# A change to a kernel

A Trainium2 kernel in raw Bass. Each change is traced through the code before it is run; then its result is given, and at the end why.

## The inputs

From the reference program:

~~~python
D_MODEL = 1024
BATCH = 1
SEQ = 256
DEPTH = 2
HEAD_DIM = 64
GRID_W = 64
Q_BLOCK = 128
EPS = 1e-6
NEG_BIG = -1e30
F_MIN = 1e-6
A_HEADS = 6
A_KV_HEADS = 2
ROPE_THETA = 10000.0
B_HEADS = 4
B_KEY_DIM = 64
B_CHUNK = 64
C_HEADS = 6
C_KV_HEADS = 2
C_BRANCHES = ((128, 1), (512, 4), (2048, 16))
D_FF = 2816
CONV_W = 3
A_W = A_HEADS * HEAD_DIM
B_W = B_HEADS * HEAD_DIM
B_K = B_HEADS * B_KEY_DIM
C_W = C_HEADS * HEAD_DIM
MIX_W = A_W + B_W + C_W
SPLITS = (A_W, A_KV_HEADS * HEAD_DIM, A_KV_HEADS * HEAD_DIM,
          B_K, B_K, B_K, B_W, B_W,
          C_W, C_KV_HEADS * HEAD_DIM, C_KV_HEADS * HEAD_DIM)
IN_W = sum(SPLITS)
CONV_CH = 512
CONV_K = 3
FOX_HEADS = 8
FOX_WIDTH = FOX_HEADS * HEAD_DIM
EVEN_IN = 3 * CONV_CH + 3 * FOX_WIDTH + FOX_HEADS
NSA_GROUPS = 4
NSA_HPG = 4
NSA_HEADS = NSA_GROUPS * NSA_HPG
NSA_WIDTH = NSA_HEADS * HEAD_DIM
NSA_KV = NSA_GROUPS * HEAD_DIM
CMP_LEN = 32
CMP_STRIDE = 16
SLC_LEN = 64
SLC_TOPN = 16
WINDOW = 512
SLC_QCHUNK = 16
def setup_inputs(seed=0):
    out = dict(first_inputs(seed))
    for name, value in second_inputs(seed + 1).items():
        if name != "x":
            out[name + "_2"] = value
    return out
def setup_inputs(seed=0):
    import zlib
    import numpy as np
    out = dict(_drawn_inputs(seed))
    spreads = {}
    factors = {'norm_g': 4.089,
     'a_q_norm': 8.0,
     'a_k_norm': 8.0,
     'b_out_norm': 8.0,
     'c_q_norm': 8.0,
     'c_k_norm': 8.0,
     'conv_b': 5.767,
     'ada_b_2': 5.015,
     'norm_g_2': 2.739,
     'even_q_g_2': 56.248,
     'even_k_g_2': 56.525,
     'odd_b_gate_2': 64.0,
     'odd_q_g_2': 47.817,
     'odd_k_g_2': 43.206,
     'odd_cmp_pos_2': 50.295,
     'rel_table_2': 26.28,
     'even_b_f_2': 30.912,
     'odd_cmp_w1_2': 3.312,
     'odd_cmp_w2_2': 2.738,
     'peer_w_q_2': 3.102,
     'peer_keys_2': 3.149,
     'peer_u_2': 3.807,
     'peer_v_2': 3.122}
    for name, (base, spread) in spreads.items():
        noise = np.random.default_rng([zlib.crc32(name.encode()), seed]).standard_normal(out[name].shape)
        drawn = base * np.exp(spread * noise) if base else spread * noise
        out[name] = jnp.asarray(drawn.astype(out[name].dtype))
    for name, factor in factors.items():
        out[name] = (out[name] * factor).astype(out[name].dtype)
    return out
~~~

## The kernel

This version passes the check below. Parts that the changes do not touch are left out, as marked.

~~~python
import math
from contextlib import ExitStack
import numpy as np
import concourse.bass as bass
from concourse import mybir
F32 = mybir.dt.float32
BF16 = mybir.dt.bfloat16
U32 = mybir.dt.uint32
ALU = mybir.AluOpType
ACT = mybir.ActivationFunctionType
AX = mybir.AxisListType
P = 128
D = 1024
T = 256
HD = 64
DC = D // P
TT = T // P
DEPTH = 2
# ... lines 19 to 21 left out
FF = 2816
FC = FF // P
# ... lines 24 to 26 left out
RING = 8
ADA_RING = 4
ADA = 6 * DC
N_CMP, CMP_LEN, CMP_STRIDE = 15, 32, 16
NSA_H, REL_BUCKETS, REL_MAX = 16, 32, 128
PH, NK, TOPK = 8, 128, 16
U_IN, U_OUT, U_UP, U_DOWN = 22, DC, 2 * FC, FC
# ... lines 34 to 40 left out
FOX_ORDER = (6, 7, 8, 9, 12, 0, 1, 2, 3, 4, 5, 10, 11)
# ... lines 42 to 44 left out
HB = PH // 2
SETS = ((0, 64), (64, 32))
NS = sum(n for _, n in SETS)
ND = T - NS
# ... lines 49 to 51 left out
GATES = ND // 4
GPG = GATES // (NG // 2)
def columns():
    at, n = {}, 0
# ... lines 56 to 66 left out
        at[name] = n
        n += k
    return at, n
COL, N_COL = columns()
# ... lines 71 to 142 left out
    A = np.asarray
# ... lines 144 to 146 left out
    xT = g["x"][0].T.reshape(DC, P, T).transpose(1, 0, 2)
# ... lines 148 to 184 left out
    order = [(2 * gg + hh) * 4 + j for gg in range(2) for j in range(4) for hh in range(2)]
# ... lines 186 to 192 left out
        cut = np.split(w, np.cumsum([384, 128, 128, 256, 256, 256, 256, 256, 384, 128]), 1)
# ... lines 194 to 202 left out
        order = [h for p in range(3) for h in (p, p + 3)] + [6, 7, 8, 9] + [10 + h for p in range(3) for h in (p, p + 3)]
# ... lines 204 to 209 left out
        blocks = g["w_down"][l].reshape(FC, P, DC, P).transpose(2, 0, 1, 3).reshape(FC, 8, P, P)
# ... lines 211 to 257 left out
def build(nc, io, out):
    ctx = ExitStack()
    with ctx:
        sb = lambda name, shape, dt=F32: ctx.enter_context(nc.sbuf_tensor(name, shape, dt))
        sems = {}
        def sem(name):
            if name not in sems:
                sems[name] = ctx.enter_context(nc.semaphore(name))
            return sems[name]
        ring = sb("ring", [P, RING, DC, P])
        xT = sb("xT", [P, DC, T])
        hT = sb("hT", [P, DC, T])
# ... lines 270 to 272 left out
        mod = sb("mod", [P, 2 * DEPTH, 6, DC])
        gscale = sb("gscale", [P, 2 * DEPTH, 2, DC])
        std = sb("std", [P, T])
        rstd = sb("rstd", [P, T])
        epsc = sb("epsc", [P, 1])
# ... lines 278 to 295 left out
        ident, ones, blk, rot = const("ident"), const("ones"), const("blk"), const("rot")
        cos, sin, iota, half, lvl = const("cos"), const("sin"), const("iota"), const("half"), const("lvl")
# ... lines 298 to 310 left out
        mixT = place(DC, T)
        sq = place(DC, T)
# ... lines 313 to 337 left out
        zT = place(FC, T)
# ... lines 339 to 361 left out
        bias = place(NSA_H, T)
# ... lines 363 to 409 left out
        HALF = NK // 2
# ... lines 411 to 418 left out
        lev = [ctx.enter_context(nc.psum_tensor(f"lev{i}", [P, 1024], F32)) for i in range(2)]
# ... lines 420 to 422 left out
        S = lambda u: lev[0][:, 512 * (u % 2):512 * (u % 2) + 512].rearrange("p (h k) -> p h k", h=2)
        PTb = lambda u: lev[1][:, 512 * (u % 2):512 * (u % 2) + 512].rearrange("p (h c q) -> p h c q", h=2, c=2)
        job = {}
        NATT = 12
# ... lines 427 to 434 stand in the diff
            plan(("statC", l), 2)
            plan(("rot", l), 2)
            plan(("in", l), 2, 9)
            plan(("ob", l), 1)
# ... lines 439 to 456 stand in the diff
                plan(("ps", 0), 1, k - 1)
        plan(("ps", 0), 5, 3)
        plan(("norm", 6), 1)
        beside = {3: [("kc", 1, 0), ("vc", 2, 0)], 4: [("statK", 1, 0)], 6: [("statN", 4, 0)], 8: [("statN", 2, 4)],
                  10: [("cs", 2, 0)], 9: [("ct", 1, 0)]}
        for k in NSA_ORDER:
            plan(("cmp",) if k == "w1" else ("nin",), 2 if k == "w1" else 1, 0 if k == "w1" else k)
# ... lines 464 to 471 stand in the diff
                plan(("ps", 1), 1, k - 1)
        plan(("ps", 1), 5, 3)
        bank_of = lambda *j: banks[job[j] % 4]
        filled = lambda *j: (sem(f"filled{job[j] % 4}"), job[j] // 4 + 1)
        freed = lambda *j: (sem(f"freed{job[j] % 4}"), job[j] // 4 + 1)
# ... lines 477 to 494 left out
        def nsa_units():
            us = []
            for c in range(8):
                g2, j = c // 4, c % 4
                for t in range(TT):
                    for br in range(2):
                        at = (8 * g2 + j) * 3 + 1 + br
                        us.append(Unit(rawQ[:, c, t * P:(t + 1) * P], kzN[:, br, g2], vN[:, br, g2],
# ... lines 503 to 505 left out
                                       first=br == 0, last=br == 1))
# ... lines 507 to 510 left out
        all_units = [un for l in range(DEPTH) for un in units_of(l)] + fox_units() + nsa_units()
        biased = [un.bias is not None for un in all_units]
        def scores_read(u):
# ... lines 514 to 526 stand in the diff
        ex = ctx.enter_context(nc.Block())
        def counter(eng, chain):
            n = {}
            def seq(ins, signal=chain, value=None):
                if value is None:
                    n[signal] = n.get(signal, 0) + 1
                    ins.then_inc(sem(signal), 1)
                    eng.wait_ge(sem(signal), n[signal])
                else:
                    ins.then_inc(signal, 1)
                    eng.wait_ge(signal, value)
            return seq
        @ex.sync
        def _(sp):
# ... lines 541 to 555 left out
                    sp.wait_ge(sem("units_used"), u - RING + 1)
# ... lines 557 to 559 left out
            sp.dma_start(xT[:, :, :], io["xT_in"]).then_inc(sem("x_in"), 16)
            sp.dma_start(consts[:, 0:FIRST], io["consts"][:, 0:FIRST]).then_inc(sem("ones_in"), 16)
            load_ada(12)
            for l in range(DEPTH):
                turns = iter(ADA_TURNS[l][1:])
                for k in range(U_LAYER):
# ... lines 566 to 576 left out
                    at = k - (U_IN + U_OUT)
# ... lines 578 to 589 left out
                            sp.wait_ge(sem("units_used"), g * RING + (base + k - RING + 1))
# ... lines 591 to 600 left out
            for k in range(U_NSA + U_PQ):
                load_unit(io["stream_nsa"][k], B_NSA + k)
                if k == 6:
                    sp.wait_ge(sem("sums_y"), 1)
                    sp.dma_start(bias.rearrange("p h k -> p (h k)"), io["rel"]).then_inc(sem("rel_in"), 16)
                    sp.dma_start(keysb[:, :], io["small"][:, 4 * P:6 * P]).then_inc(sem("keys_in"), 16)
            load_experts(1)
            for k in range(4):
                sp.wait_ge(sem("x_ready"), 4 * 7 + k + 1)
                sp.dma_start(out[:, 2 * k:2 * k + 2], xT[:, 2 * k:2 * k + 2]).then_inc(sem("out_written"), 16)
# ... lines 611 to 627 stand in the diff
                return ring[:, u % RING]
            def open_job(*j):
                if job[j] >= 4:
                    pe.wait_ge(freed(*j)[0], freed(*j)[1] - 1)
                return bank_of(*j)
            def norm_stat(o):
                b = open_job("norm", o, 0)
                for c in range(DC):
# ... lines 636 to 641 stand in the diff
                    for sv in before.get(c, ()):
                        pe.wait_ge(*sv)
                    if first:
                        pe.wait_ge(sem("h_ready"), h0 + c + 1)
                    mm(b[:, k * T:(k + 1) * T], w[:, c], src[:, c], i == 0, i == DC - 1,
                       signal if i == DC - 1 else None)
# ... lines 648 to 659 left out
            def level(l, k):
# ... lines 661 to 663 left out
                if l > 0 and k < 2:
                    pe.wait_ge(sem("pt_ready"), l * NATT)
# ... lines 666 to 671 left out
                for h in range(4):
                    for t in range(TT):
                        s = 1 - t if k == 0 else t
                        mm(out_[:, h, t], kk[:, h, s * P:(s + 1) * P], qq[:, h, t * P:(t + 1) * P],
                           signal=sem("lev_filled") if h == 3 and t == 1 else None)
            def attention(name, us, u0, beside={}):
                n, jobs = len(us), 0
                for step in range(n + 4):
                    if step in beside:
                        beside[step]()
                    if step < n:
# ... lines 683 to 686 left out
                        for hh in range(2):
                            f = un.forget is not None
                            mm(S(u)[:, hh, 0:nk], un.q, un.kz[:, hh, 0:nk], stop=not f,
                               signal=sem("scores_filled") if hh and not f else None)
                            if f:
                                mm(S(u)[:, hh, 0:nk], sel8[:, un.forget[hh]], cum[:, 0:nk], start=False,
                                   signal=sem("scores_filled") if hh else None)
                    if 0 <= step - 3 < n:
# ... lines 695 to 699 left out
                        for hh in range(2):
                            for c in range(nc_):
                                ins = nc.tensor.transpose(PTb(u)[:, hh, c], pr[:, u % 4, hh, c * P:(c + 1) * P], ident)
                                if hh and c == nc_ - 1:
                                    ins.then_inc(sem("pt_filled"), 1)
                    if 0 <= step - 4 < n:
# ... lines 706 to 714 left out
                        for hh in range(2):
                            for c in range(nc_):
                                end = hh and c == nc_ - 1
                                mm(ob[:, 0:P], un.v[:, c, hh], pt[:, u % 2, hh, c],
                                   un.first and un.pre is None and hh + c == 0, bool(end) and un.last,
# ... lines 720 to 731 stand in the diff
                    if k in (8, 9):
                        tile_nat(b, 0, None)
                        tile_nat(b, 1, filled("in", l, k)[0])
# ... lines 735 to 752 left out
                def outputs_B():
                    pe.wait_ge(sem("lev_freed"), 9 * (l + 1))
                    b = open_job("ob", l, 0)
                    for cc in range(2):
                        for t in range(TT):
                            for i, (h, s, at) in enumerate([(2 * cc + k, t if dd else 1 - t, ATd if dd else ATo)
                                                            for k in range(2) for dd in range(2)]):
                                mm(b[:, cc * T + t * P:cc * T + (t + 1) * P], vB[:, s, h], at[:, h, t], i == 0, i == 3,
                                   filled("ob", l, 0)[0] if cc and t and i == 3 else None)
                attention(("att", l), units_of(l), l * NATT,
                          {2: outputs_B, NATT: lambda: stat("statB", l, 1, "sqB", l + 1),
# ... lines 764 to 780 stand in the diff
                            at = (2 * k + j) * FC + c
                            if at % 8 == 0:
                                w = next_unit()
                            if k == 0 and j == 0:
# ... lines 785 to 790 stand in the diff
                    pe.wait_ge(*freed("pq", p, k % 4))
                    b = open_job("ps", p, k)
                    for j in range(2):
# ... lines 794 to 802 stand in the diff
                for k in range(3, 8):
                    scores(k)
            def experts(p):
# ... lines 806 to 808 left out
                for c in range(DC):
                    ins = nc.tensor.transpose(lev[0][0:NS, c * P:(c + 1) * P], hT[:, c, 0:NS], ident)
                ins.then_inc(sem("xn_filled"), 1)
                def gates_of(half, g, k):
# ... lines 813 to 816 left out
                    for t in range(4):
                        for i in range(PARTS):
                            ins = nc.tensor.matmul(gate_banks[half][k % 2][:, t * 256:t * 256 + HALF], hot_r[:, k % 2, t],
                                                   hot_c[:, k % 2, t, i], start=i == 0, stop=i == PARTS - 1)
                    ins.then_inc(sem("gates_filled"), 1)
                gate_at = {k * RING // GPG: k for k in range(2 * GPG)}
                def inputs(g0, g1, gates, beside={}):
                    n = 2 if gates else 1
                    with pe.Fori(0, (g1 - g0) // n) as g:
                        for k in range(n * RING):
# ... lines 827 to 834 left out
                            for c in range(DC):
                                ins = nc.tensor.matmul(banks[k // 2 % 4][:, (k % 2) * ND:(k % 2 + 1) * ND],
                                                       ring[:, u % RING, c], hT[:, c, NS:T], start=c == 0, stop=c == DC - 1)
                                if c == 0:
                                    ins.then_inc(sem("units_used"), 1)
                                if c == DC - 1 and k % 2:
                                    ins.then_inc(sem("act_filled"), 1)
# ... lines 842 to 852 left out
                def turn_choices():
                    pe.wait_ge(sem("xn_staged"), 2 * (p + 1))
                    pe.wait_ge(sem("eid_ready"), 4 * (p + 1))
                    for t in range(TT):
# ... lines 857 to 859 left out
                        ins.then_inc(sem("chosen_filled"), 1)
# ... lines 861 to 872 left out
                def outputs(g0, g1, gates):
                    n = 2 if gates else 1
                    a = acts[:, g0 * RING:g1 * RING].rearrange("p (g k) t -> p g k t", k=n * RING)
                    with pe.Fori(0, (g1 - g0) // n) as g:
                        for k in range(n * RING):
# ... lines 878 to 881 left out
                            for c in range(DC):
                                ins = nc.tensor.matmul(lev[c // 4][:, (c % 4) * T + NS:(c % 4 + 1) * T], ring[:, u % RING, c],
                                                       a[:, bass.ds(g, 1), k], start=False, stop=True,
                                                       skip_group_check=True)
                                if c == 0:
                                    ins.then_inc(sem("units_used"), 1)
# ... lines 888 to 890 left out
                def add_rows(i):
                    t0, n = SETS[i]
                    pe.wait_ge(sem("rows_used"), p * NR + sum(SET_ROWS[:i + 1]))
                    for c in range(DC):
                        ins = nc.tensor.matmul(lev[c // 4][:, (c % 4) * T + t0:(c % 4) * T + t0 + n], ysum[i][:, c * P:(c + 1) * P],
                                               folds[:, t0:t0 + n], start=False, stop=True, skip_group_check=True)
                    return ins
                add_rows(0)
# ... lines 899 to 911 stand in the diff
                    tile_nat(b, 1, filled("fin", k)[0])
# ... lines 913 to 919 stand in the diff
                    for i in range(4):
                        b = open_job("statF", i)
                        mm(b[:, :], blk, sq[:, 2 * i:2 * i + 2], signal=filled("statF", i)[0])
            pe.wait_ge(sem("qkF"), 1)
            pe.wait_ge(sem("vF_ready"), 1)
# ... lines 925 to 935 stand in the diff
            def compress():
                pe.wait_ge(sem("pos_ready"), 1)
                for kv in range(2):
                    bm = open_job("cmp", kv)
                    pe.wait_ge(*freed("nin", kv))
                    for l in range(CMP_LEN):
# ... lines 942 to 944 left out
                        at = l // CMP_STRIDE
# ... lines 946 to 976 left out
            def compressed_probabilities():
                b = open_job("ct", 0)
                for t in range(TT):
                    pe.wait_ge(sem("pcs_ready"), t + 1)
                    for c in range(2):
                        mm(b[:, (2 * t + c) * P:(2 * t + c + 1) * P], pcs[:, t, 8 * c:8 * c + 8].rearrange("p h n -> p (h n)"),
                           ident, signal=filled("ct", 0)[0] if t and c else None)
# ... lines 984 to 1008 left out
            pe.wait_ge(sem("kN_ready"), 1)
            pe.wait_ge(sem("vN_ready"), 1)
# ... lines 1011 to 1021 stand in the diff
        def _(act):
            seq = counter(act, "act_chain")
            A = nc.scalar.activation
            def wait(*sv):
# ... lines 1026 to 1042 stand in the diff
            def roots(dst, name, l, n):
                for i in range(n):
                    wait(*filled(name, l, i))
                    A(dst[:, 2 * i:2 * i + 2], bank_of(name, l, i)[:, :].rearrange("p (a t) -> p a t", a=2), ACT.Sqrt,
                      bias=epsc[:, :], scale=1.0 / HD).then_inc(freed(name, l, i)[0], 1)
# ... lines 1048 to 1060 left out
            def attention(name, us, u0, beside={}):
# ... lines 1062 to 1064 left out
                for un in us:
# ... lines 1066 to 1068 left out
                    else:
                        mids += 1
                        ends.append((sem("pv_mid"), mids))
# ... lines 1072 to 1095 left out
            def experts(p):
# ... lines 1097 to 1100 left out
                for k in range(4):
                    wait(*filled("pq", p, k))
                    A(qP[:, 2 * k:2 * k + 2], bank_of("pq", p, k)[:, :].rearrange("p (a t) -> p a t", a=2), ACT.Copy)\
                        .then_inc(freed("pq", p, k)[0], 1)
# ... lines 1105 to 1108 left out
                if p == 0:
                    act.sem_inc(sem("act_freed"), 4)
# ... lines 1111 to 1119 left out
                for i, (t0, n) in enumerate(SETS):
                    for at in range(0, P, n):
                        act.dma_start(xn[i][at:at + n], staged[t0:t0 + n]).then_inc(sem(f"xn_in{i}"), 16)
# ... lines 1123 to 1311 left out
            for k in NSA_ORDER:
# ... lines 1313 to 1365 left out
                elif k == 7:
                    wait(*freed("nin", 7))
                    A(sq[:, 0:4], rawK.rearrange("p a c t -> p (a c) t"), ACT.Square).then_inc(sem("sqN"), 1)
                elif k == 8:
                    wait(sem("q_ready"), 1)
                    for i in (4, 5):
                        wait(*filled("statN", i))
                        A(rsQ[:, 2 * (i - 4):2 * (i - 4) + 2], pair(bank_of("statN", i)), ACT.Sqrt, bias=epsc[:, :],
                          scale=1.0 / HD).then_inc(freed("statN", i)[0], 1)
            wait(*filled("ct", 0))
            A(pcT, bank_of("ct", 0)[:, :].rearrange("p (t c q) -> p t c q", t=TT, c=2), ACT.Copy).then_inc(freed("ct", 0)[0], 1)
# ... lines 1377 to 1380 left out
        def _(pool):
# ... lines 1382 to 1395 left out
            for l in range(DEPTH):
                attention(("att", l), units_of(l), l * NATT)
                for k in range(FC):
                    g = l * FC + k
                    pool.wait_ge(sem("a_silu"), g + 1)
                    G.tensor_tensor(zT[:, k], sa[:, g % 2], cv[:, g % 4, 1], ALU.mult).then_inc(sem("z_ready"), 1)
# ... lines 1402 to 1410 left out
                        pool.wait_ge(sem("units_used"), B_PEER[p] + NK + NK // 2 + (k - PACED) * (NK // 2 - 4) // (NR - PACED))
# ... lines 1412 to 1418 left out
        def _(dve):
            V = nc.vector
            seq = counter(dve, "dve_chain")
            def wait(*sv):
                dve.wait_ge(*sv)
            ada_n = [0]
            def do_ada(k):
                for _ in range(min(k, EARLY - ada_n[0])):
                    n = ada_n[0]
                    if n < 16:
                        wait(sem(f"ada_first{n // 2}"), 32)
                    else:
                        wait(sem(f"ada_in{n % ADA_RING}"), 16 * ((n - 16) // ADA_RING + 1))
                    if n == DEPTH * ADA:
                        wait(sem("c_silu"), 2)
                    l, ch = n // ADA, n % ADA
                    seq(V.tensor_tensor_reduce(out=junk, in0=ada_slot(n), in1=crow[:, l // DEPTH], scale=1.0,
                                               scalar=0.0, op0=ALU.mult, op1=ALU.add,
                                               accum_out=mod[:, l, ch // DC, ch % DC:ch % DC + 1]), "ada_used")
                    ada_n[0] += 1
            def mods(l, a, b):
                m = mod[:, l, a:b]
                seq(V.tensor_tensor(m, m, col("bada", l, a * DC, (b - a) * DC).rearrange("p (a c) -> p a c", c=DC), ALU.add))
                for w in range(2):
                    if a <= 3 * w + 1 < b:
                        g = col(f"ng{w + 1}", l, 0, DC) if l < DEPTH else col("png", None, ((l - DEPTH) * 2 + w) * DC, DC)
                        seq(V.tensor_scalar(gscale[:, l, w], mod[:, l, 3 * w + 1], 1.0, None, ALU.add))
                        seq(V.tensor_tensor(gscale[:, l, w], gscale[:, l, w], g, ALU.mult))
            def invert_std(o):
                wait(*freed("norm", o, 0))
                seq(V.reciprocal(rstd[:, :], std[:, :]))
            def norm(o):
                l, w = o // 2, o % 2
                if o:
                    invert_std(o)
# ... lines 1454 to 1475 stand in the diff
                for step in range(n + 5):
                    if step in beside:
                        beside[step]()
# ... lines 1479 to 1508 left out
            V.memset(epsc[:, :], EPS).then_inc(sem("eps_set"), 1)
# ... lines 1510 to 1524 left out
            do_ada(14)
            invert_std(0)
# ... lines 1527 to 1533 stand in the diff
                    wait(sem("consts_in"), 16)
                for k in range(2):
                    wait(*filled("in", l, k))
# ... lines 1537 to 1539 left out
                    dve.sem_inc(sem("fx_ready"), 1)
# ... lines 1541 to 1585 left out
                for step in range(11):
# ... lines 1587 to 1601 left out
                    if step >= 2:
# ... lines 1603 to 1605 left out
                        src = lev[g % 2][:, :].rearrange("p (h t q) -> p h t q", h=4, t=TT)
# ... lines 1607 to 1617 left out
                def norm_B():
                    seq(V.scalar_tensor_tensor(out=oB, in0=oB, scalar=col("bo", l), in1=rsq[:, 0:2], op0=ALU.mult, op1=ALU.mult))
                    wait(sem("gate_silu"), l + 1)
                    seq(V.tensor_tensor(mixT[:, 3:5], oB, gB, ALU.mult), "mixB")
                attention(("att", l), units_of(l), l * NATT, ADA_UNITS[l],
                          {0: lambda: roots_C(3), 1: lambda: roots_C(0), 2: lambda: roots_C(1), 3: lambda: roots_C(2), 4: norm_C, NATT + 2: lambda: roots_B(0), NATT + 3: lambda: roots_B(1)})
# ... lines 1624 to 1633 stand in the diff
                    b = bank_of("up", l, k)
                    for hh in range(2):
                        n = hh * FC + k
# ... lines 1637 to 1640 left out
                        fin = V.scalar_tensor_tensor(out=c[:, 0:T - 1], in0=u[:, 1:T], scalar=col("cw2", l, n),
                                                     in1=c[:, 0:T - 1], op0=ALU.mult, op1=ALU.add)
                        if hh:
                            seq(fin, freed("up", l, k)[0], freed("up", l, k)[1])
                        else:
                            seq(fin)
# ... lines 1647 to 1656 stand in the diff
                    if hh == 0:
                        seq(last)
                return last
            picks = [0]
            def pick(ins, behind=1):
                ins.then_inc(sem("pick_chain"), 1)
# ... lines 1663 to 1678 left out
            def choose(p, t, b, beside, row=None):
                h0 = HB * b
# ... lines 1681 to 1749 left out
            def experts(p):
                done = [0, 0]
                def add():
                    k = done[1]
                    n = p * NR + k
                    y = ysum[row_set(k)]
                    wait(sem("weighted"), n + 1)
                    if n:
                        wait(sem("rows_used"), n)
                    V.scalar_tensor_tensor(out=y, in0=rows[:, n % ROWS, D:2 * D], scalar=row_act[:, k:k + 1], in1=y,
                                           op0=ALU.mult, op1=ALU.add).then_inc(sem("rows_used"), 1)
                    done[1] += 1
# ... lines 1762 to 1791 left out
                if p == 0:
                    dve.sem_inc(sem("gates_used"), 2)
                def columns_of(step):
                    n = 2 * p * GATES + step
                    half, q = step // GATES, step % GATES
                    if n >= 2:
                        wait(sem("gates_filled"), n - 1)
                    for t in range(4):
                        at = 4 * q + t
                        ins = V.scalar_tensor_tensor(
# ... lines 1802 to 1804 left out
                    ins.then_inc(sem("hot_cols"), 1)
                def weigh(step):
                    n = 2 * p * GATES + step
                    half, q = step // GATES, step % GATES
# ... lines 1809 to 1825 left out
                wait(sem("sums_y"), p + 1)
                for c in range(DC):
                    V.scalar_tensor_tensor(out=xT[:, c], in0=lev[c // 4][:, (c % 4) * T:(c % 4 + 1) * T],
# ... lines 1829 to 1835 stand in the diff
            for i, (t0, n) in enumerate(SETS):
                seq(V.tensor_reduce(folds[:, t0:t0 + n], ident.rearrange("p (s n) -> p n s", n=n), AX.X, ALU.add))
            for i, at in enumerate((const("first"), iota[:, 0:TOPK])):
# ... lines 1839 to 1843 left out
            wait(*filled("fin", 12))
            R8 = slice(0, 8)
            seq(V.tensor_scalar(cum[R8], bank_of("fin", 12)[R8, 0:T], col("bf")[R8], None, ALU.add), *freed("fin", 12))
# ... lines 1847 to 1857 left out
            for i in range(2):
                wait(*freed("fin", 2 + i))
                wait(*filled("fin", 4 + i))
                x = prod[:, 2 * i:2 * i + 2]
                seq(V.tensor_tensor(x, x, pair(bank_of("fin", 4 + i)), ALU.mult), *freed("fin", 4 + i))
            fcw = lambda j, c: col("fcw", None, 4 * j + c)
            for c in range(4):
# ... lines 1865 to 1867 left out
                seq(V.scalar_tensor_tensor(out=y[:, 2:T], in0=x[:, 0:T - 2], scalar=fcw(0, c), in1=y[:, 2:T], op0=ALU.mult, op1=ALU.add))
            wait(*freed("fin", 1))
            seq(V.tensor_tensor(mixT[:, 0:4], cmid, cbT, ALU.mult), "conv_out")
# ... lines 1871 to 1878 stand in the diff
            seq(V.memset(cbias, NEG))
            seq(V.memset(pcs, 0.0))
            seq(V.memset(hidrep, 0.0), "nsa_zero")
# ... lines 1882 to 1885 left out
            dve.sem_inc(sem("pos_ready"), 1)
# ... lines 1887 to 1892 left out
            dve.sem_inc(sem("Vc_ready"), 1)
# ... lines 1894 to 1897 left out
            dve.sem_inc(sem("kzc_ready"), 1)
# ... lines 1899 to 1931 left out
                seq(V.tensor_tensor(pc(t), pc(t), cmask[:, t].unsqueeze(1).broadcast_to([P, NSA_H, N_CMP]), ALU.mult), "pcs_ready")
            wait(*freed("nin", 9))
# ... lines 1934 to 1941 stand in the diff
def kernel(**inputs):
    from concourse import bacc
    from concourse.bass_utils import run_bass_kernel_spmd
# ... lines 1945 to 1951 left out
~~~

## The check

Each version is built for the chip and then run in the instruction-level simulator with its race detector on. The run must end, and the outputs must be finite and agree with the reference within bounds. A version can fail by a data race, a semaphore race, a deadlock, NaN or inf, wrong values, a read of memory that it has not written, or a refusal by the build. The simulator fills memory that was never written with NaN and refuses most reads of bytes that still belong to an earlier tile.

## Change 1, to the kernel above

~~~diff
--- before.py
+++ after.py
@@ -427,8 +427,13 @@
         def plan(name, n, first=0):
             for i in range(first, first + n):
                 job[name + (i,)] = len(job)
+        def plan_halves(o):
+            for t in range(TT):
+                plan(("half", o), 1, t)
+                plan(("norm", o), 1, t)
         for l in range(DEPTH):
-            plan(("norm", 2 * l), 1)
+            if l == 0:
+                plan(("norm", 0), 1)
             plan(("in", l), 7)
             plan(("statA", l), 2)
             plan(("in", l), 2, 7)
@@ -439,18 +444,18 @@
             plan(("att", l), 8)
             plan(("statB", l), 1)
             plan(("att", l), NATT - 8, 8)
-            plan(("out", l), 4)
-            plan(("norm", 2 * l + 1), 1)
+            plan(("out", l), 3)
+            plan_halves(2 * l + 1)
             plan(("up", l), FC)
-            plan(("down", l), 4)
-        plan(("norm", 4), 1)
+            plan(("down", l), 3)
+            plan_halves(2 * l + 2)
         for k in FOX_ORDER:
             plan(("fin",), 1, k)
             if k == 0:
                 plan(("statF",), 4)
         plan(("attF",), 8)
-        plan(("foxout",), 4)
-        plan(("norm", 5), 1)
+        plan(("foxout",), 3)
+        plan_halves(5)
         for k in range(4):
             plan(("pq", 0), 1, k)
             if k:
@@ -464,8 +469,8 @@
             for name, n, first in beside.get(k, ()):
                 plan((name,), n, first)
         plan(("attN",), 16)
-        plan(("nsaout",), 4)
-        plan(("norm", 7), 1)
+        plan(("nsaout",), 3)
+        plan_halves(7)
         for k in range(4):
             plan(("pq", 1), 1, k)
             if k:
@@ -514,13 +519,15 @@
             if biased[u]:
                 return sem("scores_read"), 2 * sum(biased[:u + 1])
             return sem("exp_ready"), 2 * (u + 1)
-        ADA_TURNS = [[24] + [2] * FC + [6] * 4, [0] + [2] * FC + [6] * 4]
-        ADA_LEVELS, ADA_UNITS, ADA_OUT = [4, 0], [[0] * 6 + [1] * 6, [0] * NATT], [(4, 4, 3, 3), (0, 0, 0, 0)]
+        ADA_TURNS = [[24] + [2] * FC + [8, 8, 8, 0], [0] + [2] * FC + [8, 8, 8, 0]]
+        ADA_LEVELS, ADA_UNITS, ADA_OUT = [4, 0], [[0] * 6 + [1] * 6, [0] * NATT], [(5, 5, 4, 0), (0, 0, 0, 0)]
         EARLY = 2 * DEPTH * ADA
         ADA_FOX = EARLY - 16 - sum(map(sum, ADA_TURNS))
         FIRST = CONST["ones"][1]
         EARLY_DOTS = 16
         LAG = 2
+        HALVED = (1, 2, 3, 4, 5, 7)
+        half_of = lambda t: slice(t * P, (t + 1) * P)
         PACED = EARLY_DOTS + 2 * GATES * 23 // 32 + 3
         dots_at = lambda step: EARLY_DOTS + step * 23 // 32
         row_set = lambda k: 0 if k < SET_ROWS[0] else 1
@@ -611,17 +618,20 @@
             sp.wait_ge(sem("out_written"), 4 * 16)
         @ex.tensor
         def _(pe):
-            state = {"unit": -1, "pending": False}
+            state = {"unit": -1, "pending": 0, "held": 0}
             def mm(o, lhsT, rhs, start=True, stop=True, signal=None, **kw):
                 ins = nc.tensor.matmul(o, lhsT, rhs, start=start, stop=stop, **kw)
                 if signal is not None:
                     ins.then_inc(signal, 1)
                 elif state["pending"]:
                     ins.then_inc(sem("units_used"), 1)
-                    state["pending"] = False
-            def next_unit():
-                if state["unit"] >= 0:
-                    state["pending"] = True
+                    state["pending"] -= 1
+            def next_unit(hold=False):
+                if hold:
+                    state["held"] += 1
+                elif state["unit"] >= 0:
+                    state["pending"] += 1 + state["held"]
+                    state["held"] = 0
                 state["unit"] += 1
                 u = state["unit"]
                 pe.wait_ge(sem(f"unit_in{u % RING}"), 16 * (u // RING + 1))
@@ -636,6 +646,39 @@
                     if c % 2 == 0:
                         pe.wait_ge(sem("sq_ready"), 4 * o + c // 2 + 1)
                     mm(b[:, 0:T], ones, sq[:, c], c == 0, c == DC - 1, filled("norm", o, 0)[0] if c == DC - 1 else None)
+            def norm_part(o, t, chunks):
+                b = open_job("norm", o, t) if 0 in chunks else bank_of("norm", o, t)
+                for c in chunks:
+                    if t == 0 and c == 6:
+                        pe.wait_ge(sem("sq_half"), HALVED.index(o) + 1)
+                    elif c % 2 == 0:
+                        pe.wait_ge(sem("sq_ready"), 4 * o + c // 2 + 1)
+                    mm(b[:, 0:P], ones, sq[:, c, half_of(t)], c == 0, c == DC - 1,
+                       None if c < DC - 1 else filled("norm", o, t)[0])
+            def last_tiles(o, src):
+                w = [next_unit(), next_unit(hold=True)]
+                for t in range(TT):
+                    b = open_job("half", o, t)
+                    for k in range(2):
+                        for c in range(DC):
+                            mm(b[:, k * P:(k + 1) * P], w[k][:, c], src[:, c, half_of(t)], c == 0, c == DC - 1,
+                               filled("half", o, t)[0] if k and c == DC - 1 else None)
+                        if t and not k:
+                            norm_part(o, 0, (6, 7))
+                    norm_part(o, t, range(6))
+            def first_tiles(j, o):
+                n = HALVED.index(o)
+                b = open_job(*j)
+                w = [next_unit(), next_unit(hold=True)]
+                for t in range(TT):
+                    for k in range(2):
+                        for c in range(DC):
+                            if k == 0:
+                                pe.wait_ge(*((sem("h_ready"), DC * o + c + 1) if t else (sem("h_half"), DC * n + c + 1)))
+                            mm(b[:, k * T + t * P:k * T + (t + 1) * P], w[k][:, c], hT[:, c, half_of(t)], c == 0, c == DC - 1,
+                               filled(*j)[0] if t and k and c == DC - 1 else None)
+                        if t == 0 and k == 0:
+                            norm_part(o, 1, (6, 7))
             def tile_T(b, k, src, signal, first=False, h0=0, before={}, order=range(DC)):
                 w = next_unit()
                 for i, c in enumerate(order):
@@ -720,12 +763,15 @@
                                    None if not end else filled(*j)[0] if un.last else sem("pv_mid"))
             pe.wait_ge(sem("ones_in"), 16)
             for l in range(DEPTH):
-                norm_stat(2 * l)
                 if l == 0:
+                    norm_stat(0)
                     pe.wait_ge(sem("consts_in"), 16)
                 for k in range(4):
+                    if l and not k:
+                        first_tiles(("in", l, 0), 2 * l)
+                        continue
                     b = open_job("in", l, k)
-                    tile_T(b, 0, hT, None, first=k == 0, h0=16 * l)
+                    tile_T(b, 0, hT, None, first=k == 0)
                     tile_T(b, 1, hT, filled("in", l, k)[0])
                 for k in range(4, 11):
                     b = open_job("in", l, k)
@@ -764,17 +810,18 @@
                            6: lambda: pe.wait_ge(sem("qkC"), l + 1)})
                 mixed = {c: [freed("att", l, 2 * (c if c < 3 else c - 2) + t) for t in range(TT)] for c in (0, 1, 2, 5, 6, 7)}
                 mixed[3] = [(sem("mixB"), l + 1)]
-                for k in range(4):
+                for k in range(3):
                     b = open_job("out", l, k)
                     tile_T(b, 0, mixT, None, before={} if k else mixed, order=(0, 1, 2, 5, 6, 7, 3, 4))
                     tile_T(b, 1, mixT, filled("out", l, k)[0])
-                norm_stat(2 * l + 1)
-                for k in range(FC):
+                last_tiles(2 * l + 1, mixT)
+                first_tiles(("up", l, 0), 2 * l + 1)
+                for k in range(1, FC):
                     b = open_job("up", l, k)
-                    tile_T(b, 0, hT, None, first=k == 0, h0=16 * l + 8)
+                    tile_T(b, 0, hT, None)
                     tile_T(b, 1, hT, filled("up", l, k)[0])
                 w = None
-                for k in range(4):
+                for k in range(3):
                     b = open_job("down", l, k)
                     for j in range(2):
                         for c in range(FC):
@@ -785,6 +832,27 @@
                                 pe.wait_ge(sem("z_ready"), l * FC + c + 1)
                             mm(b[:, j * T:(j + 1) * T], w[:, at % 8], zT[:, c], c == 0, c == FC - 1,
                                filled("down", l, k)[0] if j and c == FC - 1 else None)
+                o = 2 * l + 2
+                halves = [open_job("half", o, t) for t in range(TT)]
+                for c in range(FC):
+                    at = 6 * FC + c
+                    if at % 8 == 0:
+                        w = next_unit()
+                    for t in range(TT):
+                        mm(halves[t][:, 0:P], w[:, at % 8], zT[:, c, half_of(t)], c == 0, c == FC - 1)
+                blocks = []
+                for t in range(TT):
+                    for c in range(FC):
+                        at = 7 * FC + c
+                        if t == 0:
+                            if at % 8 == 0:
+                                w = next_unit(hold=True)
+                            blocks.append(w[:, at % 8])
+                        mm(halves[t][:, P:2 * P], blocks[c], zT[:, c, half_of(t)], c == 0, c == FC - 1,
+                           filled("half", o, t)[0] if c == FC - 1 else None)
+                        if t and c == 7:
+                            norm_part(o, 0, (6, 7))
+                    norm_part(o, t, range(6))
             def scores_of_keys(p):
                 pe.wait_ge(sem("keys_in"), 16 * (p + 1))
                 def scores(k):
@@ -794,9 +862,10 @@
                         h = 2 * (k % 4) + j
                         mm(b[:, j * T:(j + 1) * T], qP[:, h, (k // 4) * P:(k // 4 + 1) * P], keysb[:, :],
                            signal=filled("ps", p, k)[0] if j else None)
-                for k in range(4):
+                first_tiles(("pq", p, 0), 5 + 2 * p)
+                for k in range(1, 4):
                     b = open_job("pq", p, k)
-                    tile_T(b, 0, hT, None, first=k == 0, h0=8 * (5 + 2 * p))
+                    tile_T(b, 0, hT, None)
                     tile_T(b, 1, hT, filled("pq", p, k)[0])
                     if k:
                         scores(k - 1)
@@ -899,13 +968,13 @@
                 outputs(NG - 2, NG, False)
                 add_rows(1).then_inc(sem("sums_y"), 1)
                 state["unit"] += 2 * NK
-                state["pending"] = False
+                state["pending"] = 0
             def mm_(o, lhsT, rhs, signal=None):
                 ins = nc.tensor.matmul(o, lhsT, rhs, start=True, stop=True)
                 if signal is not None:
                     ins.then_inc(signal, 1)
-            norm_stat(4)
-            for k in FOX_ORDER:
+            first_tiles(("fin", FOX_ORDER[0]), 4)
+            for k in FOX_ORDER[1:]:
                 b = open_job("fin", k)
                 if k in (10, 11):
                     tile_nat(b, 0, None)
@@ -913,7 +982,7 @@
                 elif k == 12:
                     tile_T(b, 0, hT, filled("fin", k)[0])
                 else:
-                    tile_T(b, 0, hT, None, first=k == FOX_ORDER[0], h0=32)
+                    tile_T(b, 0, hT, None)
                     tile_T(b, 1, hT, filled("fin", k)[0])
                 if k == 0:
                     pe.wait_ge(sem("sqF"), 1)
@@ -925,11 +994,11 @@
             attention(("attF",), fox_units(), F0)
             mixed = {4 + c: [freed("attF", 2 * c + t) for t in range(TT)] for c in range(4)}
             mixed[0] = [(sem("conv_out"), 1)]
-            for k in range(4):
+            for k in range(3):
                 b = open_job("foxout", k)
                 tile_T(b, 0, mixT, None, before={} if k else mixed)
                 tile_T(b, 1, mixT, filled("foxout", k)[0])
-            norm_stat(5)
+            last_tiles(5, mixT)
             scores_of_keys(0)
             experts(0)
             norm_stat(6)
@@ -1011,11 +1080,11 @@
             pe.wait_ge(sem("Vc_ready"), 1)
             attention(("attN",), nsa_units(), N0)
             mixed = {c: [freed("attN", 2 * c + t) for t in range(TT)] for c in range(8)}
-            for k in range(4):
+            for k in range(3):
                 b = open_job("nsaout", k)
                 tile_T(b, 0, mixT, None, before={} if k else mixed)
                 tile_T(b, 1, mixT, filled("nsaout", k)[0])
-            norm_stat(7)
+            last_tiles(7, mixT)
             scores_of_keys(1)
             experts(1)
         @ex.scalar
@@ -1026,17 +1095,44 @@
                 act.wait_ge(*sv)
             def norm(o):
                 A(tiny[:, :], epsc[:, :], ACT.Sqrt).then_inc(sem("act_free"), 1)
-                for k in range(4):
-                    if o:
-                        wait(sem("x_ready"), 4 * (o - 1) + k + 1)
-                    A(sq[:, 2 * k:2 * k + 2], xT[:, 2 * k:2 * k + 2], ACT.Square).then_inc(sem("sq_ready"), 1)
-                wait(*filled("norm", o, 0))
-                A(std[:, :], bank_of("norm", o, 0)[:, 0:T], ACT.Sqrt, bias=epsc[:, :], scale=1.0 / D)\
-                    .then_inc(freed("norm", o, 0)[0], 1)
                 l, w = o // 2, o % 2
+                def square(k, of, signal):
+                    A(sq[:, 2 * k:2 * k + 2, of], xT[:, 2 * k:2 * k + 2, of], ACT.Square).then_inc(sem(signal), 1)
+                def root(t, of):
+                    wait(*filled("norm", o, t))
+                    b = bank_of("norm", o, t)
+                    A(std[:, of], b[:, 0:of.stop - of.start], ACT.Sqrt, bias=epsc[:, :], scale=1.0 / D)\
+                        .then_inc(freed("norm", o, t)[0], 1)
+                def shift(c, of, signal):
+                    A(hT[:, c, of], hT[:, c, of], ACT.Identity, bias=mod[:, l, 3 * w, c:c + 1]).then_inc(sem(signal), 1)
+                full = slice(0, T)
+                if o not in HALVED:
+                    for k in range(4):
+                        if o:
+                            wait(sem("x_ready"), 4 * (o - 1) + k + 1)
+                        square(k, full, "sq_ready")
+                    root(0, full)
+                    for c in range(DC):
+                        wait(sem("h_scaled"), 8 * o + c + 1)
+                        shift(c, full, "h_ready")
+                    return
+                n = HALVED.index(o)
+                for k in range(3):
+                    wait(sem("x_ready"), 4 * (o - 1) + k + 1)
+                    square(k, full, "sq_ready")
+                wait(*freed("half", o, 0))
+                square(3, half_of(0), "sq_half")
+                root(0, half_of(0))
+                for c in range(DC):
+                    wait(sem("half_scaled"), 8 * n + c + 1)
+                    shift(c, half_of(0), "h_half")
+                    if c == 1:
+                        wait(sem("x_ready"), 4 * (o - 1) + 4)
+                        square(3, half_of(1), "sq_ready")
+                root(1, half_of(1))
                 for c in range(DC):
                     wait(sem("h_scaled"), 8 * o + c + 1)
-                    A(hT[:, c], hT[:, c], ACT.Identity, bias=mod[:, l, 3 * w, c:c + 1]).then_inc(sem("h_ready"), 1)
+                    shift(c, half_of(1), "h_ready")
             def drain(dst, *j):
                 wait(*filled(*j))
                 A(dst, bank_of(*j)[:, :], ACT.Copy).then_inc(freed(*j)[0], 1)
@@ -1454,22 +1550,41 @@
                 for c in range(DC):
                     V.scalar_tensor_tensor(out=hT[:, c], in0=xT[:, c], scalar=gscale[:, l, w, c:c + 1], in1=rstd[:, :],
                                            op0=ALU.mult, op1=ALU.mult).then_inc(sem("h_scaled"), 1)
-            def residual(name, l, which, beside=(0, 0, 0, 0)):
-                for k in range(4):
+            def residual(o, name, l, which, beside=(0, 0, 0, 0), late=None):
+                def add(b, k, of, w, signal):
+                    for j in range(2):
+                        c = 2 * k + j
+                        V.scalar_tensor_tensor(out=xT[:, c, of], in0=b[:, j * w:(j + 1) * w],
+                                               scalar=mod[:, l, which, c:c + 1], in1=xT[:, c, of],
+                                               op0=ALU.mult, op1=ALU.add).then_inc(signal[0] if j else sem("x_half"), 1)
+                    wait(*signal)
+                def add_half(t):
+                    wait(*filled("half", o, t))
+                    add(bank_of("half", o, t), 3, half_of(t), P, freed("half", o, t))
+                def scale(t, c, signal):
+                    V.scalar_tensor_tensor(out=hT[:, c, half_of(t)], in0=xT[:, c, half_of(t)],
+                                           scalar=gscale[:, o // 2, o % 2, c:c + 1], in1=rstd[:, half_of(t)],
+                                           op0=ALU.mult, op1=ALU.mult).then_inc(sem(signal), 1)
+                for k in range(3):
                     do_ada(beside[k])
                     wait(*filled(*name, k))
-                    b = bank_of(*name, k)
-                    for j in range(2):
-                        n = 2 * k + j
-                        ins = V.scalar_tensor_tensor(out=xT[:, n], in0=b[:, j * T:(j + 1) * T],
-                                                     scalar=mod[:, l, which, n:n + 1], in1=xT[:, n],
-                                                     op0=ALU.mult, op1=ALU.add)
-                        if j == 1:
-                            ins.then_inc(freed(*name, k)[0], 1)
-                        else:
-                            ins.then_inc(sem("x_half"), 1)
-                    wait(*freed(*name, k))
+                    add(bank_of(*name, k), k, slice(0, T), T, freed(*name, k))
                     dve.sem_inc(sem("x_ready"), 1)
+                do_ada(beside[3])
+                if late:
+                    late()
+                add_half(0)
+                wait(*freed("norm", o, 0))
+                seq(V.reciprocal(rstd[:, half_of(0)], std[:, half_of(0)]))
+                for c in range(DC):
+                    scale(0, c, "half_scaled")
+                    if c == 1:
+                        add_half(1)
+                        dve.sem_inc(sem("x_ready"), 1)
+                wait(*freed("norm", o, 1))
+                seq(V.reciprocal(rstd[:, half_of(1)], std[:, half_of(1)]))
+                for c in range(DC):
+                    scale(1, c, "h_scaled")
             def attention(name, us, u0, projections=None, beside={}):
                 n, jobs = len(us), 0
                 projections = projections or [0] * n
@@ -1527,7 +1642,8 @@
             do_ada(2)
             mods(0, 0, 2)
             for l in range(DEPTH):
-                norm(2 * l)
+                if l == 0:
+                    norm(0)
                 for z in (vA, vC, vB, Cx[:, :, 0:1]):
                     seq(V.memset(z, 0.0))
                 if l == 0:
@@ -1624,10 +1740,7 @@
                 norm_B()
                 if l == 0:
                     mods(0, 2, 3)
-                residual(("out", l), l, 2, ADA_OUT[l])
-                if l == 0:
-                    mods(0, 3, 5)
-                norm(2 * l + 1)
+                residual(2 * l + 1, ("out", l), l, 2, ADA_OUT[l], None if l else lambda: mods(0, 3, 5))
                 for k in range(FC):
                     g = l * FC + k
                     wait(sem("conv_mid"), 2 * (g + 1))
@@ -1647,10 +1760,7 @@
                     do_ada(ADA_TURNS[l][1 + k])
                 if l == 0:
                     mods(0, 5, 6)
-                residual(("down", l), l, 5, ADA_TURNS[l][1 + FC:])
-                if l == 0:
-                    mods(1, 0, 6)
-            mods(2, 0, 6)
+                residual(2 * l + 2, ("down", l), l, 5, ADA_TURNS[l][1 + FC:], lambda: mods(l + 1, 0, 6))
             def k_norms(dst, raw, rs, lo, hi):
                 for hh, g in enumerate((lo, hi)):
                     last = V.scalar_tensor_tensor(out=dst[:, :, hh], in0=raw, scalar=g, in1=rs, op0=ALU.mult, op1=ALU.mult)
@@ -1829,7 +1939,6 @@
                                            scalar=mod[:, 2 + p, 5, c:c + 1], in1=xT[:, c], op0=ALU.mult, op1=ALU.add)\
                         .then_inc(sem("x_ready" if c % 2 else "x_half"), 1)
                 dve.wait_ge(sem("x_ready"), 4 * (6 + 2 * p))
-            norm(4)
             seq(V.memset(fzero, 0.0))
             seq(V.memset(cum, 0.0))
             seq(V.memset(zero[:, :], 0.0))
@@ -1871,8 +1980,7 @@
             wait(*freed("fin", 11))
             dve.sem_inc(sem("vF_ready"), 1)
             attention(("attF",), fox_units(), F0)
-            residual(("foxout",), 2, 2)
-            norm(5)
+            residual(5, ("foxout",), 2, 2)
             experts(0)
             seq(V.memset(vN, 0.0))
             seq(V.memset(kvc[:, :, 2], 0.0))
@@ -1934,8 +2042,7 @@
             dve.sem_inc(sem("vN_ready"), 1)
             wait(sem("rel_in"), 16)
             attention(("attN",), nsa_units(), N0)
-            residual(("nsaout",), 3, 2)
-            norm(7)
+            residual(7, ("nsaout",), 3, 2)
             experts(1)
 INPUTS = ("xT_in", "params", "consts", "mixer_consts", "rel", "c_rows", "ada", "small",
           "stream_first", "stream_fox", "stream_nsa", "peer_u", "peer_v", "peer_rows")
~~~

### Trace

1. The hunks in order.
 - plan: `plan_halves(o)` adds jobs half0, norm0, half1, norm1; `out`, `down`, `foxout` and `nsaout` shrink to 3 jobs; the separate norm jobs 1–5 and 7 go.
 - Constants: ADA_TURNS ends in 8,8,8,0; ADA_OUT is (5,5,4,0); `HALVED` and `half_of` are new.
 - PE: `pending` becomes a count and `held` is new; `norm_part`, `last_tiles` and `first_tiles` are new; the end of `down` is rewritten; call sites for in, out, up, fin, pq, foxout and nsaout change.
 - ACT: `norm` is split, with new semaphores sq_half, half_scaled and h_half.
 - DVE: `residual` absorbs the norm and the mods; `norm` stays for 0 and 6.

2. Job numbers. Let half0 = n, so norm0 = n+1, half1 = n+2, norm1 = n+3 in four different banks, and down/out 0..2 = n-3..n-1. PE opens half0 (needs n-4: up 21, or att 11), norm0 (needs job 0 of the three), half1 (job 1), norm1 (job 2). The next `first_tiles` job is n+4 and needs half0 freed. In `down` both halves are opened before norm0; half1 needs only down 1 freed, which DVE does after down 1 is filled. The order of opening does not disturb any bank's own counter.

3. Does every renamed job exist? `("norm",0)` is planned for l == 0, `("norm",6)` still stands, and HALVED covers 1,2,3,4,5,7. `plan(("norm", o), 1, t)` yields the key ("norm",o,t). References to ("out",l,3) in omitted lines cannot be seen; the printed ones are all changed.

4. PSUM groups. `first_tiles` writes columns 0:128, 256:384, 128:256, 384:512 of one bank, each run closed at c = 7 before the next starts. The Trainium skill's PSUM page says `first_mm` clears the whole bank's bits, not its data, so finished runs keep their values. The norm group stays open from c = 0..5 to 6,7, but the matmuls between go to half1 or the next job, other banks. In `down`, the interleaved groups lie in halves[0] and halves[1], also two banks, and the P:2P runs start after the 0:P runs have stopped.

5. Sharing of banks between engines. DVE reads half0 after filled half0; PE is then in norm0 or half1. ACT reads norm0 after its filled; PE is in half1, norm1 or n+4. n+4 shares half0's bank and waits its freed. No pair meets.

6. Unit release in `last_tiles`: let the first unit be U. `next_unit()` sets pending 1 for U-1, the hold sets held 1. The next `next_unit()` adds 1+1 = 2, given to the next two unsignalled matmuls, all behind the last reads of U and U+1. At that time used = U; loading U+3 needs used ≥ U-4. No block.

7. Unit release in `down`. k = 0..2 consumes blocks 0..131, units 0..16 with 16 half used. The sixth row is at = 132..153: units 17, 18, 19 open at 136, 144, 152. The seventh is 154..175: w is still unit 19, then 160 and 168 are held (20, 21). `blocks` keeps the 22 views for t = 1. The next call adds 1+2 = 3, total 22. Units 22 and 23 need used ≥ 16 and it is 19. Before `experts`, the call for pq 1 clears `held`, so `pending = 0` loses nothing new.

8. Semaphore sums per halved o. x_ready: 3 plus 1 after `add_half(1)` = 4, matching `4 * (o - 1) + 4`, and `4 * (6 + 2 * p)` still holds. sq_ready: 3 full plus the second half of pair 3 = 4. sq_half: 1, against index+1. half_scaled and h_half: 8 each, against 8n+c+1. h_scaled and h_ready: 8, so offset 8*o holds, norm 6 included.

9. Does the waiting close into a cycle? PE `norm_part(o, 0, (6, 7))` waits sq_half; ACT waits freed half0; DVE needs filled half0, already issued. ACT takes root 0, DVE scales chunks 0 and 1, then `add_half(1)` needs half1, filled inside `last_tiles` after those two norm matmuls. ACT shifts 0 and 1, waits x_ready, squares the second half, then shifts 2..7. PE in `first_tiles` needs 8 h_half, all before ACT's root 1, then issues norm1's last two, then waits h_ready. The chain runs forward.

10. Is `freed("half", o, 0)` enough for ACT to read xT[:,6]? It sits on the j = 1 instruction; j = 0 signals only x_half. The skill's PSUM page calls the VectorE queue strict FIFO and has an attached increment fire on completion. Whether that alone orders the j = 0 write for the detector is less explicit, but `experts` signals `"x_ready" if c % 2 else "x_half"` and ACT's norm 6 squares both chunks behind the odd one, so the same ordering is already relied upon. Small residual doubt.

11. Overwrites of hT: `scale(0, c)` follows freed norm0, hence the norm matmuls that PE issued after all older hT reads; MATMULs complete in program order per the skill's TensorE page. `scale(1, c)` writes the other token half while PE reads the first. rstd and std are split alike; each reciprocal goes through `seq`, so scales read landed values. xT chunk 6,7 halves are waited on inside `add`.

12. Overwrites of sq: pair 3's second half is written after x_ready and read under sq_ready 4o+4. The memsets of vA etc. in layer 1 now follow freed norm1, which is behind the last zT and sq reads. Where `place` puts sq against zT is left out; squares of pairs 0..2 already ran beside zT reads, and now pair 3's first half does too.

13. The moved mods. `mods(0,3,5)` needs 40 dots: 16+4+6+14 = 40, done after the third do_ada. `mods(1,0,6)` needs 96: 40+44+24 = 108. `mods(2,0,6)` needs 144: 108+44+24 = 176. ADA_FOX stays 192-16-160 = 16. `late()` precedes every scale of that norm, so gscale and the shift's mod are ready.

14. Can the earlier dot demand starve? SP may be held by units_used, but PE runs down 0..2 with no down bank freed, giving used = 16 and loads up to unit 23, past all 22. SP's block on the ada slots begins at the same lead of 4 as with turns of 6. The exact load points are in omitted lines.

15. Operands: [P,128] slices on both sides in the half `add` and root, [P,2,128] in the half square; nothing new touches PSUM from GpSimd. Three more semaphores; the total is not printed.

16. No fault was found in the printed lines. The riskiest new access is ACT's half square of xT chunks 6,7, closed by `wait(*freed("half", o, 0))`; next is the rewrite of hT's first half, closed by DVE's `wait(*freed("norm", o, 0))`. Residual risk lies in the hidden overlay and SP load points. The forecast is a pass.

Verdict before the run: it passes the check (chance of passing: 80 in 100).

### Result

The version passed the check. It also gave the right result on a Trainium2 chip.

## Why change 1 passed

A near version failed with a data race:

~~~text
RaceCondition: Single-core race (core 0)
WRITE(ring) without proper synchronization with prior op WRITE(ring) that updates unit_in1 to 992, but this WRITE only waited on unit_in1 >= 976. Both are SDMA packets (numbered per (queue, engine) ring, over the whole run, in the order their producers registered them): prior is packets on HWDGE queue of SP (qSPDynamicHW) engines 0,1,2,3,4,5,6,7,8,9,10,11,12,13,14,15 (#690 on engine 0); current is packets on HWDGE queue of SP (qSPDynamicHW) engines 0,1,2,3,4,5,6,7,8,9,10,11,12,13,14,15 (#700 on engine 0): same ring (engine 0), but no packet from #690 up to (not including) #700 carries DMB or W [cut]
[cut]
~~~

From that version to this one:

~~~diff
--- before.py
+++ after.py
@@ -969,5 +969,5 @@
                 add_rows(1).then_inc(sem("sums_y"), 1)
                 state["unit"] += 2 * NK
-                state["pending"] = -1
+                state["pending"] = 0
             def mm_(o, lhsT, rhs, signal=None):
                 ins = nc.tensor.matmul(o, lhsT, rhs, start=True, stop=True)
~~~

The riskiest piece of bookkeeping is turning `pending` from a flag into a count. `mm` tests `elif state["pending"]:` and then subtracts one, so the count must be zero when `experts` ends. `state["pending"] = 0` ensures that.

The near version sets `-1`, which is truthy and moves further from zero. `norm_stat(6)` comes next; its seven unsignalled matmuls, c = 0..6, each add one to `units_used` with no unit consumed.

The message fits. `unit_in1` at 992 is the 62nd load of slot 1, unit 489; the next is 497. If each `tile_nat` takes one unit, the plan gives 192 + 41 + 256 = 489 units through `experts(0)`, so 489 is the first unit afterwards. Unit 497 needs `units_used` ≥ 490. The true count is 488, since the last expert unit is released by the first unsignalled matmul after the next `next_unit()`. Seven surplus increments make 495. SP may then refill slot 1 before PE has waited for unit 489, so the write is ordered only behind 976. With zero, 488 admits loads only up to unit 495.

The rule comes from the code, `sp.wait_ge(sem("units_used"), u - RING + 1)`. The message shows its breach. The DMA page adds that two DMAs on one queue are not ordered.

The half-token handoffs hold too: `wait(*freed("half", o, 0))` covers the early square, and `wait(*freed("norm", o, 0))` covers the rewrite of hT.

The trace in hindsight. The forecast was right. Step 7 decided the case the near version breaks: it recounted 22 units for `down`, saw that the pq 1 call clears `held`, and closed `pending = 0` as losing nothing. It did not say that the count must be exactly zero there. Steps 2, 8 and 9 close the bank, semaphore and cycle risks, and their numbers recount correctly, as do 40, 108, 176 and 16 in step 13. 

Steps 12 and 14 rested on left-out lines, the overlay of sq against zT and SP's load points; step 15 left the semaphore total open. The pass settles these for the simulator, together with step 10's doubt about the j = 0 write. The correct chip result agrees but proves no ordering.

To carry over. When a flag that gates a semaphore increment becomes a counter, check every reset and every truth test for values other than zero. Then compare the total of increments with the units really consumed at the next load that waits on it.
